# A change to a kernel

A Trainium2 kernel in raw Bass. Each change is traced through the code before it is run; then its result is given, and at the end why.

## The inputs

From the reference program:

~~~python
D_MODEL = 1024
BATCH = 1
SEQ = 1024
DEPTH = 1
D_CONV = D_MODEL
CONV_A_WIDTH = 31
D_RNN = 1536
N_RNN_HEADS = 16
RNN_HEAD_DIM = D_RNN // N_RNN_HEADS
CONV_B_WIDTH = 4
LRU_C = 8.0
D_FF = 4 * D_MODEL
EPS = 1e-6
SPLITS = (D_CONV, D_CONV, D_RNN, D_RNN, D_MODEL, D_MODEL)
D_IN = sum(SPLITS)
CHUNK = 64
GROUP_W = 512
N_GROUPS = 3
D_MIX = N_GROUPS * GROUP_W
H_A = 4
DH_A = GROUP_W // H_A
CONV_K = 4
POOL_WINDOWS = (2, 4, 8, 16)
N_POOL = len(POOL_WINDOWS)
DC_B = GROUP_W // N_POOL
H_C = 4
DH_C = GROUP_W // H_C
N_MEM = 256
_SIZES = (2 * GROUP_W, GROUP_W, GROUP_W, GROUP_W, 2 * H_A, GROUP_W, GROUP_W, GROUP_W, GROUP_W)
N_IN = sum(_SIZES)
_OFFS = tuple(int(v) for v in np.cumsum(_SIZES)[:-1])
_drawn_inputs = setup_inputs
def setup_inputs(seed=0):
    out = dict(first_inputs(seed))
    for name, value in second_inputs(seed + 1).items():
        if name != "x":
            out[name + "_2"] = value
    return out
def setup_inputs(seed=0):
    import zlib
    import numpy as np
    out = dict(_drawn_inputs(seed))
    spreads = {}
    factors = {'g_mix': 4.681,
     'conv_a_b': 3.622,
     'ln_g': 16.255,
     'ln_b': 26.858,
     'b_rg_a': 8.0,
     'b_rg_x': 8.0,
     'g_mlp': 3.041,
     'conv_b_2': 40.015,
     'mem_norm_g_2': 8.0,
     'mlstm_norm_g_2': 4.378,
     'pool_scale_2': 4.824}
    for name, (base, spread) in spreads.items():
        noise = np.random.default_rng([zlib.crc32(name.encode()), seed]).standard_normal(out[name].shape)
        drawn = base * np.exp(spread * noise) if base else spread * noise
        out[name] = __import__('jax').numpy.asarray(drawn.astype(out[name].dtype))
    for name, factor in factors.items():
        out[name] = (out[name] * factor).astype(out[name].dtype)
    return out
~~~

## The kernel

This version passes the check below. Parts that the changes do not touch are left out, as marked.

~~~python
import concourse.bass as bass
from concourse import mybir
from contextlib import ExitStack
F32 = mybir.dt.float32
F32R = mybir.dt.float32r
ALU = mybir.AluOpType
ACT = mybir.ActivationFunctionType
P = 128
HALF = 512
KB = 1024
SEQ = 1024
D = 1024
D_RNN = 1536
HEADS, HEAD = 16, 96
TAPS_A, TAPS_B = 31, 4
# ... lines 16 to 21 left out
TAPS_C = 4
# ... lines 23 to 25 left out
DT = D // P
# ... lines 27 to 36 left out
ROWS = sum(n for _, n in PARAMS)
assert ROWS == 4 * P
NG, GT = D_RNN // (3 * P), 3
NR = D_RNN // P
# ... lines 41 to 43 left out
NP, PAIR = NT // 2, 2 * P
PAD_A, PAD_B, PAD_C, PAD_U = TAPS_A - 1, TAPS_B - 1, TAPS_C - 1, 16
SCALE = float(HD) ** -0.5
class Points:
# ... lines 48 to 60 left out
    def at(self, *point):
        if self.rehearsing and point not in self.known:
            return next(iter(self.sems.values())), 0
        sem, value = self.known[point]
        return self.sems[sem], value
    def now(self, sem, back=0):
        return self.sems[sem], self.count[sem] - back
# ... lines 68 to 70 left out
    def wait_ge(self, sem, value):
        if self.past.get(id(sem), 0) < value:
            self.engine.wait_ge(sem, value)
            self.past[id(sem)] = value
# ... lines 75 to 83 left out
        before, self.names[i] = self.names[i], name
        return i, before
def build_program(nc, A, out):
    ctx = ExitStack()
    with ctx:
# ... lines 89 to 96 left out
        def sb(name, where, offset, shape, dt=F32):
            n = 4
            for s in shape[1:]:
                n *= s
            assert region[where] + offset + n <= ends[where], name
            return nc.alloc_sbuf_tensor_at(name, shape, dt, offset=region[where] + offset)
# ... lines 103 to 105 left out
        cut = lambda half: slice(half * HALF, (half + 1) * HALF)
        par = sb("par", "const", 0, [P, ROWS])
# ... lines 108 to 113 left out
        small = sb("small", "const", 4896, [P, 192])
# ... lines 115 to 122 left out
        offsets, row = {}, 0
# ... lines 124 to 126 left out
        C = lambda name, j: par[:, offsets[name] + j:offsets[name] + j + 1]
        CH = lambda name, j: parh[:, offsets[name] + j:offsets[name] + j + 1]
# ... lines 129 to 136 left out
        blocks, number = [], {}
# ... lines 138 to 146 left out
        EARLY, STAGED = 2, 5
        MIX = [("ya", 0), ("ya", 1), ("ya", 2), ("sa", 5), ("ya", 3), ("sa", 6), ("ya", 4), ("sa", 7), ("ya", 5), ("ya", 6), ("ya", 7)]
        FIRST = [("xb", 0, 0), ("gb", 0, 0), ("gb", 0, 1)]
        for kind, g, t in FIRST + [("xb", 0, 1), ("xb", 0, 2)]:
# ... lines 151 to 170 left out
        for kind, j in [("sa", j) for j in range(STAGED)] + MIX:
# ... lines 172 to 215 left out
        def weight_views(k):
            _, kt, cols = blocks[k]
            n = kt * cols
            return (whi[k % 3][:, 0:n].rearrange("p (k c) -> p k c", k=kt),
# ... lines 220 to 226 stand in the diff
        yb = [sb(f"yb{j}", "y", 4096 * j, [P, SEQ]) for j in range(DT)]
        o = 0
        xb_in = sb("xb_in", "g", o, [P, SEQ + 32]); o += 4 * (SEQ + 32)
        v = [sb(f"v{t}", "g", o + 4096 * t, [P, SEQ]) for t in range(GT)]; o += 4096 * GT
# ... lines 231 to 234 left out
        nsp8 = small[:, 144:144 + NR]
        def gate_pieces(g, n):
            w = (A["w_rg_a"][0], A["w_rg_x"][0])[n]
            for a, c in PAIRS:
                for q in range(4):
                    r0, r1 = max(q * HEAD, a * P), min((q + 1) * HEAD, (a + 1) * P)
                    c0, c1 = max(q * HEAD, c * P), min((q + 1) * HEAD, (c + 1) * P)
                    if r0 < r1 and c0 < c1:
# ... lines 243 to 256 stand in the diff
        xcols = [sb(f"xcols{n}", "g", 64 * KB + 2048 * n, [P, HALF]) for n in range(2)]
        squares = [sb(f"squares{n}", "g", 68 * KB + 2048 * n, [P, HALF]) for n in range(2)]
        h2 = pair("h2", "g", 0, DT)
        factor = sb("factor", "g", 64 * KB, [P, SEQ])
        tmp = [sb(f"tmp{n}", "g", 68 * KB + 2048 * n, [P, HALF]) for n in range(2)]
        ff = pair("ff", "h", 0, DT)
        GG, GF2 = small[:, 64:72], gcol[:, :].rearrange("p (j n) -> p j n", n=2)
        g_final, norm_g = (par[:, offsets[n]:offsets[n] + DT] for n in ("g_final", "norm_g_2"))
        mem_in = sb("mem_in", "g", 24 * KB, [P, NM, D])
        mem_sq = sb("mem_sq", "g", 32 * KB, [P, D])
        mn = pair("mn", "g", 8 * KB, DT, N_MEM)
        km = sb("km", "g", 0, [P, NH, N_MEM])
        vm = sb("vm", "g", 4 * KB, [P, NM, GROUP])
        sqm = [sb(f"sqm{n}", "g", 36 * KB + 4096 * n, [P, SEQ]) for n in range(2)]
        square_sum = [sb(f"square_sum{n}", "g", 44 * KB + 4096 * n, [P, SEQ]) for n in range(2)]
        tmp2 = [sb(f"tmp_2_{n}", "g", 72 * KB + 2048 * n, [P, HALF]) for n in range(4)]
        h3 = pair("h3", "h", 0, DT)
        y1 = x1
        row = [sb(f"row{n}", "g", (8 + 17 + 8) * KB + 4096 * n, [P, SEQ]) for n in range(5)]
        R = lambda n: row[n][0:NH, :]
        chunks = lambda n: row[n][0:NH, :].rearrange("p (c t) -> p c t", t=P)
        bias = small[:, 80:82]
        mm4, mp4 = small[0:NH, 84:92], small[0:NH, 92:100]
# ... lines 280 to 282 left out
        uw = [sb(f"uw{n}", "g", 8 * KB + 4224 * n, [P, PAD_U + SEQ]) for n in range(3)]
        zb = sb("zb", "g", 8 * KB + 4224 * 3, [P, SEQ])
        yp = pair("yp", "g", 25 * KB, NH)
        qc = sb("qc", "g", 8 * KB, [P, SEQ])
        zc = sb("zc", "g", 12 * KB, [P, SEQ])
        pr = [sb(f"pr{n}", "g", 16 * KB + 2048 * n, [P, 2, N_MEM]) for n in range(NT // 2)]
# ... lines 289 to 295 left out
        both = lambda p: slice(p * PAIR, (p + 1) * PAIR)
# ... lines 297 to 327 left out
        points = Points({n: ctx.enter_context(nc.semaphore(n)) for n in signals}
                        | {f"{n}_landed": ctx.enter_context(nc.semaphore(f"{n}_landed")) for n in landings})
        up, at, now = points.up, points.at, points.now
        place = {}
        def sync(sp):
            w = Once(sp)
            loaded = [0]
            def landed(name, *point):
                return up(f"{name}_landed", *point, by=16)
            def ahead(k):
                while loaded[0] <= min(k + 1, last_block):
                    i = loaded[0]
                    loaded[0] += 1
                    pieces, kt, cols = blocks[i]
                    view = raw[i % 2][:, 0:kt * cols].rearrange("p (k c) -> p k c", k=kt)
                    if i >= 2:
                        w.wait_ge(*at("w", i - 2))
                    if i == number["gates"]:
                        w.wait_ge(*at("cleared"))
                    for n, ((c0, c1), src) in enumerate(pieces):
                        point = [("raw", i)] if n == len(pieces) - 1 else []
                        sp.dma_start(view[:, :, c0:c1], src).then_inc(*landed(f"raw{i % 2}", *point))
            def load_x(half, j):
                sp.dma_start(x_in[:, j:j + 2, cut(half)], x_t[:, j:j + 2, cut(half)]).then_inc(*landed(f"x{half}_{j}", ("x_in", j, half)))
            def load_gates(g):
                for n in range(2):
# ... lines 354 to 357 left out
                    for m, (dst, src) in enumerate(pieces):
                        point = [("gate_w", g, n)] if m == len(pieces) - 1 else []
                        sp.dma_start(dst, src).then_inc(*landed(f"gate{n}", *point))
            for j in range(0, DT, 2):
                load_x(0, j)
            sp.dma_start(ident[:], A["ident"]).then_inc(*landed("ident", ("ident",)))
            sp.dma_start(par[:], A["par"]).then_inc(*landed("par", ("par_in",)))
            ahead(0)
            for j in range(0, DT, 2):
                load_x(1, j)
# ... lines 368 to 376 stand in the diff
                    spill(2 * g - 2)
                    spill(2 * g - 1)
                ahead(number["yb", g, 3] + 1)
            w.wait_ge(*at(f"vg{NG - 1}_lo", GT - 1, 1))
            w.wait_ge(*at("gate", NG - 1, GT - 1, 1, 1))
            for j in range(KEPT):
                w.wait_ge(*at("spilled", j))
                sp.dma_start(uc[j][:], uc_dram[j]).then_inc(*landed(f"uc{j}", ("reloaded", j)))
            ahead(number["ya", DT - 1] + 3)
            for j in range(DT):
                ahead(number["wo", j] + 2)
                for half in range(2):
                    if j:
                        w.wait_ge(*at("x1", j - 1, half))
                    else:
                        w.wait_ge(*at("un_lo", DT - 1, 1))
                        w.wait_ge(*at("mixed", DT - 1, 1))
                    sp.dma_start(xcols[half][:], x_t[:, j, cut(half)]).then_inc(
                        *landed(f"xc{half}", ("xcols", j, half)))
            ahead(number["w1", FC - 1, DT - 1] + 2)
            w.wait_ge(*at("w1", FC - 1, DT - 1, 1))
            sp.dma_start(mem_in[:], A["mem_2"][0].rearrange("(t p) d -> p t d", p=P)).then_inc(*landed("mem", ("mem_in",)))
            ahead(number["kv", 2 * NH - 1] + 2)
            sp.dma_start(bias[0:NH, 0:1], A["b_gates_2"][:, 0:NH].rearrange("l n -> n l")).then_inc(*landed("bias"))
            sp.dma_start(bias[32:32 + NH, 0:1], A["b_gates_2"][:, NH:2 * NH].rearrange("l n -> n l")).then_inc(
                *landed("bias", ("bias",)))
            ahead(number["gates"] + 2)
            w.wait_ge(*at("m_row"))
            sp.dma_start(rows_dram[0], R(1)).then_inc(*landed("row_out"))
            w.wait_ge(*at("nb_row"))
            sp.dma_start(rows_dram[1], R(4)).then_inc(*landed("row_out"))
            sp.dma_start(mp_dram, mp4).then_inc(*landed("row_out", ("rows_out",)))
            w.wait_ge(*at("rows_out"))
            sp.dma_start(mprev[:].rearrange("p (h c) -> p h c", h=NH), mp_dram.partition_broadcast(P)).then_inc(
                *landed("mp", ("mprev",)))
            sp.dma_start(rcnt[:], A["rcnt"]).then_inc(*landed("rcnt", ("rcnt",)))
            for g in range(NH):
                ahead(number["za", g] + 2)
                w.wait_ge(*at("za_gate", g, 1))
                sp.dma_start(sz_dram[g], work[g % 2][:, 0:SEQ]).then_inc(*landed(f"sz_out{g % 2}", ("sz_out", g)))
            w.wait_ge(*at("za", NH - 1, 1))
            for p in range(NP):
                sp.dma_start(mb[:, :, both(p)], rows_dram[0, :, both(p)].partition_broadcast(P)).then_inc(*landed(f"mb{p}", ("mb", p)))
                sp.dma_start(nb[:, :, both(p)], rows_dram[1, :, both(p)].partition_broadcast(P)).then_inc(*landed(f"nb{p}", ("nb", p)))
            ahead(last_block)
            def gate_load(p):
# ... lines 423 to 425 left out
                sp.dma_start(sz[:, :, both(p)], sz_dram[:, :, both(p)].rearrange("h p t -> p h t")).then_inc(
                    *landed(f"sz_in{p}", ("sz", p)))
            def store(t):
                w.wait_ge(*at("x3", t))
                sp.dma_start(out_rows[:, t, :], x3[t % 2][:]).then_inc(*landed(f"out{t % 2}", ("stored", t)))
            for c in range(NT):
                if c % 2 == 0:
                    gate_load(c // 2)
                if c == 0:
                    sp.dma_start(last_raw[:], w_out2[0:GROUP, 3 * PAIR:4 * PAIR].rearrange("(k p) c -> p k c", p=P)).then_inc(
                        *landed("last", ("last_raw",)))
                    sp.dma_start(grow[:], A["final_norm_g_2"].partition_broadcast(P)).then_inc(*landed("gain", ("gain",)))
# ... lines 438 to 444 left out
        def tensor(pe):
# ... lines 446 to 460 left out
            def block_product(k, name, right, right_name, half, c=0, kt=DT, k0=0, stop=True, used=True):
# ... lines 462 to 464 left out
                cs = slice(c * P, (c + 1) * P)
# ... lines 466 to 488 left out
            def x_sums(half):
                b = bank("x_sums", half)
                w.wait_ge(*at("x_total", DT - 1, half))
                for q in range(4):
                    last = pe.matmul(b[:, q:q + 1], x_total[half][:, q * P:(q + 1) * P], ones[:, 0:1], start=True, stop=True)
                last.then_inc(*up("pe_done", ("x_sum", half)))
            def x_spread(half):
# ... lines 496 to 504 stand in the diff
                        hi, lo = weight_views(k)
                        w.wait_ge(*at("w", k))
                        point = [(*key, half)] + ([("used", k)] if half else []) if n == DT - 1 else None
                        three_products(b[:], (hi[:, n, :], lo[:, n, :]), (h[0][n][:, cut(half)], h[1][n][:, cut(half)]), n == 0, point)
            def gate_tile(g, c):
                rows_ = [a for a, cc in PAIRS if cc == c]
                for n in range(2):
                    w.wait_ge(*at("gate_w", g, n))
                    for half in range(2):
                        b = bank("gate", g, c, n, half)
                        for m, a in enumerate(rows_):
# ... lines 516 to 518 left out
                        last.then_inc(*up("pe_done", ("gate", g, c, n, half)))
            def conv_blocks(j):
                block(("va", j), h, "h")
                block(("ga", j), h, "h")
# ... lines 523 to 531 stand in the diff
            for g in range(NG):
                for t in range(1 if g else 2, GT):
                    block(("gb", g, t), h, "h")
                if g + 1 < NG:
# ... lines 536 to 544 left out
                else:
# ... lines 546 to 550 left out
                    for j in range(EARLY):
                        block(("sb", j), h, "h")
                for c4 in range(4):
                    add_block(("yb", g, c4), vg, f"vg{g}", GT)
            sum_users = ring.names[4:]
            ring.names, ring.turn = ring.names[:4], 0
            def mean_sum(j):
                w.wait_ge(*(at("reloaded", j) if j < KEPT else at("uc", j)))
                for half in range(2):
                    if j == 0:
                        w.wait_ge(*at("free", *sum_users[half]))
                    sum_into(mean_banks[half], j, uc[j][:, cut(half)], ("mean_sum", j, half))
            for j in range(EARLY, DT):
# ... lines 564 to 787 left out
        def scalar(act):
            w = Once(act)
            split = [0]
            def ahead(k):
                while split[0] <= min(k, last_block):
                    i = split[0]
                    split[0] += 1
                    raw_, hi, _ = weight_tiles(i)
                    w.wait_ge(*at("raw", i))
                    if i >= 3:
                        w.wait_ge(*at("used", i - 3))
                    act.activation(hi, raw_, ACT.Copy).then_inc(*up("w_hi_done", ("w_hi", i)))
            def did(*point):
                return up("act_done", *point)
            def bank(*name):
                return banks[place[name]]
            def split_hi(name, hi, source, scale=1.0):
                act.activation(hi, source, ACT.Copy, scale=scale).then_inc(*did(name))
# ... lines 806 to 830 stand in the diff
                for half in halves:
                    w.wait_ge(*at("xb", g, t, half))
                    w.wait_ge(*(at("xb_conv", j - 1) if j else at("xb_pad")))
                    act.activation(xb_in[:, PAD_B + half * HALF:PAD_B + (half + 1) * HALF], bank("xb", g, t, half)[:], ACT.Identity,
                                   bias=C("b_in", Z_XB // P + j)).then_inc(*did(("xb_in", j, half), ("free", "xb", g, t, half)))
                if 1 in halves:
                    ahead(number["xb", g, t] + 3)
            def gb_tile(g, t, halves=(0, 1)):
# ... lines 839 to 848 left out
                w.wait_ge(*now("act_done"))
                if t:
                    w.wait_ge(*(at("gelu", j - 1)))
                elif g:
                    w.wait_ge(*at(f"vg{g - 1}_lo", GT - 1, 1))
                act.activation(T1[:], G[t][:], ACT.Square, scale=2.0 * 0.044715 ** 0.5).then_inc(*did(("G_square", j)))
                w.wait_ge(*at("G_cubic", j))
                act.activation(T1[:], T1[:], ACT.Tanh, scale=2.0 * 0.7978845608028654).then_inc(*did(("G_tanh", j)))
            def gate_tile(g, c):
# ... lines 858 to 876 left out
                    act.activation(bank("gate", g, c, 0, half)[:], T1[:, cut(half)], ACT.Exp, scale=nsp8[:, j:j + 1],
                                   bias=nsp8[:, j:j + 1]).then_inc(*did(("a_square", j, half)))
                w.wait_ge(*now("act_done"))
# ... lines 880 to 897 stand in the diff
                    act.activation(b[:], b[:], ACT.Tanh, bias=CH("b_in", Z_GA // P + j), scale=0.5).then_inc(*did(("ga_tanh", j, half)))
                ahead(number["ga", j] + 3)
            def sb_tile(j):
# ... lines 901 to 905 left out
            def sa_tile(j):
                for half in range(2):
                    w.wait_ge(*at("sa", j, half))
                    w.wait_ge(*(at("mixed", j - STAGED, half) if j >= STAGED else at("uc", DT - 1)))
                    w.wait_ge(*at("yb", NG - 1, 3, 1, 1))
                    act.activation(sa[j][:, cut(half)], bank("sa", j, half)[:], ACT.Tanh, bias=CH("b_in", Z_SA // P + j),
                                   scale=0.5).then_inc(*did(("sa_tanh", j, half), ("free", "sa", j, half)))
                ahead(number["sa", j] + 3)
            w.wait_ge(*at("par"))
# ... lines 915 to 923 left out
            w.wait_ge(*at("lam_min"))
            act.activation(small[:, 32:32 + NR], small[:, 16:16 + NR], ACT.Exp).then_inc(*did(("lam_exp",)))
            for g in range(NG):
# ... lines 927 to 947 stand in the diff
                    ahead(number["yb", g, c4] + 3)
            for j in range(EARLY, DT):
                sb_tile(j)
            for j in range(DT):
                for half in range(2):
                    at_sq = 2 * j + half
                    w.wait_ge(*at("centred", j, half))
                    w.wait_ge(*(at("var_sum", (at_sq - 4) // 2, half) if at_sq >= 4 else at("yb", NG - 1, 3, 1, 1)))
                    act.activation(sq[at_sq % 4][:], uc[j][:, cut(half)], ACT.Square).then_inc(*did(("sq", j, half)))
# ... lines 957 to 962 left out
            for half in range(2):
                for j in range(DT + 1):
                    if j < DT:
# ... lines 966 to 968 left out
                        elif half:
                            w.wait_ge(*at("silu", DT - 2 + j, 0))
                        act.activation(mean_banks[j % 2][:], uc[j][:, cut(half)], ACT.Tanh, bias=CH("ln_b", j), scale=0.5).then_inc(
                            *did(("z_tanh", j, half)))
                        w.wait_ge(*now("act_done"))
                        act.activation(uc[j][:, cut(half)], uc[j][:, cut(half)], ACT.Identity, bias=CH("ln_b", j), scale=0.5).then_inc(
                            *did(("z_half", j, half)))
                    if j:
                        w.wait_ge(*at("silu", j - 1, half))
                        split_hi(("un_hi", j - 1, half), un[0][j - 1][:, cut(half)], uc[j - 1][:, cut(half)])
                    if (half, j) in SA_AT_SILU:
                        sa_tile(2 + SA_AT_SILU.index((half, j)))
            def split_mix(j):
                w.wait_ge(*at("mixed", j, 1))
                w.wait_ge(*at("sa", DT - 1, 1))
# ... lines 984 to 996 left out
            for j in range(DT):
                ahead(number["wo", j] + 2)
                for half in range(2):
# ... lines 1000 to 1002 left out
                    if j:
                        w.wait_ge(*(at("square_total", j - 1, half) if j > 1 else at("mixed", DT - 1, 1)))
                        act.activation(squares[half][:], x1[j][:, cut(half)], ACT.Square).then_inc(*did(("squares", j, half)))
                    else:
                        w.wait_ge(*at("var", half))
                        act.activation(sum_banks[half][:], x1[j][:, cut(half)], ACT.Square).then_inc(*did(("squares", j, half)))
            def stat_square(j):
                w.wait_ge(*at("x2", j, 1))
                w.wait_ge(*(at("square_sums", j - 2) if j >= 2 else at("w1", FC - 1, DT - 1, 1)))
                to = sqm[j % 2] if j else square_sum[0]
                act.activation(to[:], x1[j][:], ACT.Square).then_inc(*did(("sqm", j)))
            for f in range(FC):
                for j in range(DT):
# ... lines 1016 to 1020 left out
                    for half in range(2):
                        t = tmp[half]
                        w.wait_ge(*at("relu", f, j, half))
                        act.activation(t[:], t[:], ACT.Square).then_inc(*did(("relu_square", f, j, half)))
                        w.wait_ge(*now("act_done"))
                        w.wait_ge(*(at("w2", f - 1, DT - 1, 1) if f else at("wo", DT - 1, 1)))
                        split_hi(("ff_hi", f, j, half), ff[0][j][:, cut(half)], t[:])
                for j in range(DT):
# ... lines 1029 to 1031 left out
                    if f == FC - 1 and j in (1, 2):
                        w.wait_ge(*at("mem_in"))
                        w.wait_ge(*now("act_done"))
                        act.activation(mem_sq[:], mem_in[:, j - 1, :], ACT.Square, accum_out=stat[:, 15 + j:16 + j]).then_inc(
# ... lines 1036 to 1071 left out
            w.wait_ge(*now("act_done"))
# ... lines 1073 to 1075 left out
            w.wait_ge(*now("act_done"))
            act.activation(R(3), R(3), ACT.Ln, bias=1.0).then_inc(*did(("f_ln",)))
            for g in range(NH):
                ahead(number["u", g] + 2)
                for half in range(2):
                    w.wait_ge(*at("u", g, half))
                    w.wait_ge(*(at("pooled_lo", g - 1) if g else at("u_clear")))
                    act.activation(uw[0][:, PAD_U + half * HALF:PAD_U + (half + 1) * HALF], bank("u", g, half)[:], ACT.Copy).then_inc(
# ... lines 1084 to 1102 left out
            for g in range(NH):
# ... lines 1104 to 1109 left out
                for tp in range(NT // 2):
                    scores = bank("scores", g, tp)[:].rearrange("p (q m) -> p q m", q=2)
                    top, total = small[:, 100 + 4 * tp:102 + 4 * tp], small[:, 102 + 4 * tp:104 + 4 * tp]
# ... lines 1113 to 1115 left out
                    act.activation(pr[tp][:, 0, :], scores[:, 0, :], ACT.Exp, bias=top[:, 0:1], scale=SCALE,
                                   accum_out=total[:, 0:1]).then_inc(*did(("exp", g, tp, 0)))
                    act.activation(pr[tp][:, 1, :], scores[:, 1, :], ACT.Exp, bias=top[:, 1:2], scale=SCALE,
                                   accum_out=total[:, 1:2]).then_inc(*did(("exp", g, tp, 1), ("free", "scores", g, tp)))
# ... lines 1120 to 1136 left out
            for j in range(2 * NH):
                to = (q_all if j < NH else k_all)[:, j % NH, :]
                ahead(number["qk", j] + 2)
                for half in range(2):
                    w.wait_ge(*at("qk", j, half))
                    w.wait_ge(*(at("qk_conv", j - 1) if j else at("qk_pad")))
                    act.activation(work[0][:, PAD_C + half * HALF:PAD_C + (half + 1) * HALF], bank("qk", j, half)[:], ACT.Copy).then_inc(
# ... lines 1144 to 1146 left out
                act.activation(work[1][:, PAD_C:PAD_C + SEQ], to, ACT.Tanh).then_inc(*did(("qk_tanh", j)))
# ... lines 1148 to 1202 left out
            def back(c):
# ... lines 1204 to 1211 left out
                act.activation(sqs[:], o_all[:, :, tok], ACT.Square).then_inc(*did(("sqs", c)))
# ... lines 1213 to 1216 left out
                act.activation(dens[:], dens[:], ACT.Square, scale=2.0 * EPS ** 0.5).then_inc(*did(("dens", c)))
# ... lines 1218 to 1227 left out
            def multiply_out(t):
                for m in range(2):
# ... lines 1230 to 1232 left out
                    act.activation(x3[t % 2][:, m * HALF:(m + 1) * HALF], b[:], ACT.Copy).then_inc(*did(("x3_copy", t, m)))
                    w.wait_ge(*now("act_done"))
                    act.activation(b[:], b[:], ACT.Square, accum_out=part[:, t, m:m + 1]).then_inc(
# ... lines 1236 to 1264 left out
        def vector(dve):
            w = Once(dve)
            split = [0]
            def ahead(k):
                while split[0] <= min(k, last_block):
                    i = split[0]
                    split[0] += 1
                    raw_, hi, lo = weight_tiles(i)
                    w.wait_ge(*at("w_hi", i))
                    if i >= 3:
                        w.wait_ge(*at("used", i - 3))
                    dve.tensor_tensor(lo, raw_, hi.bitcast(F32), ALU.subtract).then_inc(*up("w_lo_done", ("w", i)))
            def did(*point):
                return up("dve_done", *point)
            def own():
                w.wait_ge(*now("dve_done"))
            def bank(*name):
                return banks[place[name]]
            def split_lo(name, lo, value, hi, *more):
                dve.tensor_tensor(lo, value, hi.bitcast(F32), ALU.subtract).then_inc(*did(name, *more))
            def scaled_lo(name, lo, value, scale, hi, *more):
                dve.scalar_tensor_tensor(lo, value, scale, hi.bitcast(F32), ALU.mult, ALU.subtract).then_inc(*did(name, *more))
# ... lines 1287 to 1294 left out
            def x_totals(half):
                total = x_total[half]
                for j in range(1, DT):
# ... lines 1298 to 1304 stand in the diff
                w.wait_ge(*at("x_sum", half))
                dve.tensor_scalar(stat[:, columns], bank("x_sums", half)[:, 0:4], 1.0 / D, EPS, ALU.mult, ALU.add).then_inc(
                    *did((f"x{half}_mean",), ("free", "x_sums", half)))
                inverse(columns, f"x{half}")
            def h_tiles(half, follow=()):
                b = bank("x_scale", half)
                w.wait_ge(*at("x_scale", half))
                for j in range(DT + 1):
                    if j < DT:
                        if half or j >= 4:
                            w.wait_ge(*(at("h_lo", j - 4, half) if j >= 4 else at("h_lo", j + 4, 0)))
                        dve.scalar_tensor_tensor(x_z[j % 4][:], x_in[:, j, cut(half)], C("g_mix", j), b[:], ALU.mult, ALU.mult).then_inc(
                            *did(("x_z", j, half), *([("free", "x_scale", half)] if j == DT - 1 else [])))
# ... lines 1318 to 1329 stand in the diff
            dve.memset(xb_in[:, 0:PAD_B], 0.0).then_inc(*did(("xb_pad",)))
            for n in range(2):
                dve.memset(u_in[n][:, 0:PAD_A], 0.0).then_inc(*did(*([("u_pad",)] if n else [])))
            x_factors(1)
            h_tiles(1)
            def xb_tile(g, t):
                j = g * GT + t
                ahead(number["xb", g, t] + 3)
                w.wait_ge(*at("xb_in", j, 1))
                if g:
                    w.wait_ge(*at("gate", g - 1, 1 if t == 0 else 2, 1, 1))
                for m in range(TAPS_B):
                    weight, source = C("conv_b_w", m * NR + j), xb_in[:, m:m + SEQ]
                    own()
                    if m == 0:
                        dve.tensor_scalar(v[t][:], source, weight, C("conv_b_b", j), ALU.mult, ALU.add).then_inc(*did())
                    else:
                        point = [("rnn_in", g, t), ("xb_conv", j)] if m == TAPS_B - 1 else []
                        dve.scalar_tensor_tensor(v[t][:], source, weight, v[t][:], ALU.mult, ALU.add).then_inc(*did(*point))
# ... lines 1349 to 1356 left out
            def gate_tile(g, c):
# ... lines 1358 to 1368 left out
                own()
                dve.tensor_tensor(T3[:], T1[:], T3[:], ALU.mult).then_inc(*did())
                own()
# ... lines 1372 to 1395 stand in the diff
                    for c in range(2):
                        for half in range(2):
                            j = c4 * 2 + c
                            to, b = yb[j][:, cut(half)], bank("yb", g, c4, c, half)
                            w.wait_ge(*at("yb", g, c4, c, half))
                            points_ = [("yb_sum", g, j, half), ("free", "yb", g, c4, c, half)]
                            if g == 0:
                                dve.tensor_copy(to, b[:]).then_inc(*did(*points_))
                            else:
# ... lines 1405 to 1418 stand in the diff
                    dve.scalar_tensor_tensor(to, bank("ga", j, half)[:], 1.0, to, ALU.add, ALU.mult).then_inc(
                        *did(("conv_in", j, half), ("free", "ga", j, half)))
                ahead(number["ga", j] + 3)
                started[0] = j + 1
            def mix_gate(j):
                for half in range(2):
                    w.wait_ge(*at("sb_tanh", j, half))
                    w.wait_ge(*at("yb_sum", NG - 1, j, half))
                    dve.scalar_tensor_tensor(yb[j][:, cut(half)], bank("sb", j, half)[:], 1.0, yb[j][:, cut(half)], ALU.add,
                                             ALU.mult).then_inc(*did(("m", j, half), ("free", "sb", j, half)))
# ... lines 1429 to 1433 left out
            lam = par[:, offsets["lam"]:offsets["lam"] + NR]
            la, lb, lc, ld = (small[:, 16 * n:16 * n + NR] for n in range(4))
# ... lines 1436 to 1455 left out
            own()
            dve.scalar_tensor_tensor(la, ld, 2.0, la, ALU.mult, ALU.add).then_inc(*did())
            own()
# ... lines 1459 to 1464 stand in the diff
                    taps(4)
                if g + 1 < NG:
                    taps(8)
                    conv_input(2 * g)
# ... lines 1469 to 1477 left out
                    conv_input(2 * g + 1)
# ... lines 1479 to 1485 left out
                else:
# ... lines 1487 to 1489 left out
                    conv_input(2 * g)
# ... lines 1491 to 1493 left out
                    conv_input(2 * g + 1)
                    for j in range(EARLY):
# ... lines 1496 to 1535 left out
            def mix(j, half):
# ... lines 1537 to 1539 left out
                dve.scalar_tensor_tensor(sa[j][:, cut(half)], sa[j][:, cut(half)], 1.0, b[:], ALU.add, ALU.mult).then_inc(
                    *did(("free", "ya", j, half)))
                own()
                dve.tensor_tensor(yb[j][:, cut(half)], yb[j][:, cut(half)], sa[j][:, cut(half)], ALU.add).then_inc(
# ... lines 1544 to 1562 left out
            for j in range(DT):
                ahead(number["wo", j] + 2)
                for half in range(2):
# ... lines 1566 to 1571 left out
                    if j:
                        total = sum_banks[half] if j < DT - 1 else squares[half]
                        w.wait_ge(*at("squares", j, half))
                        dve.tensor_tensor(total[:], sum_banks[half][:], squares[half][:], ALU.add).then_inc(*did(("square_total", j, half)))
# ... lines 1576 to 1645 left out
            for c in range(2 * NH):
                if c == 1:
# ... lines 1648 to 1654 left out
                    dve.tensor_tensor(small[:, 72:80], stat[:, 0:8], stat[:, 0:8], ALU.mult).then_inc(*did())
                    own()
                    dve.tensor_tensor(stat[:, 8:16], stat[:, 8:16], small[:, 72:80], ALU.mult).then_inc(*did())
# ... lines 1658 to 1675 left out
            dve.scalar_tensor_tensor(R(2), R(2), 0.0, R(3), ALU.min, ALU.subtract).then_inc(*did())
# ... lines 1677 to 1682 left out
            dve.tensor_tensor(R(0), R(0), R(3), ALU.subtract).then_inc(*did(("x_row",)))
# ... lines 1684 to 1696 left out
            dve.scalar_tensor_tensor(R(4), R(3), -1.0, R(1), ALU.mult, ALU.subtract).then_inc(*did(("nb_row",)))
            def silu2(to, scratch, b, points_):
                dve.scalar_tensor_tensor(to, scratch, 1.0, b, ALU.add, ALU.mult).then_inc(*did(*points_))
            def add_blocks(key, before):
                for c4 in range(4):
                    ahead(number[key, c4] + 2)
                    for c in range(2):
                        for half in range(2):
                            j, b = c4 * 2 + c, bank(key, c4, c, half)
                            w.wait_ge(*at(key, c4, c, half))
# ... lines 1707 to 1712 left out
            for g, window in enumerate(WINDOWS):
# ... lines 1714 to 1731 left out
                dve.scalar_tensor_tensor(uw[src][:, PAD_U:], uw[src][:, PAD_U:], 1.0 / window, uw[0][:, PAD_U:], ALU.mult,
                                         ALU.subtract).then_inc(*did(("pooled", g)))
# ... lines 1734 to 1753 left out
            for g in range(NH):
                ahead(number["qc", g] + 2)
                for tp in range(NT // 2):
                    scores = bank("scores", g, tp)[:].rearrange("p (q m) -> p q m", q=2)
                    top, total = small[:, 100 + 4 * tp:102 + 4 * tp], small[:, 102 + 4 * tp:104 + 4 * tp]
# ... lines 1759 to 1765 left out
                    dve.reciprocal(total, total).then_inc(*did())
                    own()
                    for q in range(2):
                        dve.tensor_scalar(pr[tp][:, q, :], pr[tp][:, q, :], total[:, q:q + 1], None, ALU.mult).then_inc(
# ... lines 1770 to 1789 left out
            for j in range(2 * NH):
                to = (q_all if j < NH else k_all)[:, j % NH, :]
                ahead(number["qk", j] + 2)
                w.wait_ge(*at("qk_copy", j, 1))
                for m in range(TAPS_C):
                    weight, source = CH("conv_w_2", m * 2 * NH + j), work[0][:, m:m + SEQ]
                    if m == 0:
                        dve.tensor_scalar(to, source, weight, CH("conv_b_2", j), ALU.mult, ALU.add).then_inc(*did())
                    else:
                        own()
                        dve.scalar_tensor_tensor(to, source, weight, to, ALU.mult, ALU.add).then_inc(
                            *did(*([("qk_conv", j)] if m == TAPS_C - 1 else [])))
                w.wait_ge(*at("qk_tanh", j))
                dve.scalar_tensor_tensor(to, work[1][:, PAD_C:PAD_C + SEQ], 1.0, to, ALU.add, ALU.mult).then_inc(*did(("qk_silu", j)))
                if j >= NH:
                    own()
                    dve.tensor_scalar(to, to, SCALE, None, ALU.mult).then_inc(*did(("k_scaled", j)))
# ... lines 1807 to 1824 left out
            def front(c):
# ... lines 1826 to 1828 left out
                if c % 2 == 0:
                    cs, ends_ = slice(c, c + 2), mb[:, :, c * P + P - 1:(c + 2) * P:P]
                    dve.tensor_tensor(w_view[:, :, cs], xc_view[:, :, cs], ends_, ALU.subtract).then_inc(*did(("w_arg", p)))
                    w.wait_ge(*at("mprev"))
                    dve.tensor_tensor(a_view[:, :, cs], mp_view[:, :, cs], ends_, ALU.subtract).then_inc(*did(("a_arg", p)))
# ... lines 1834 to 1970 left out
~~~

## The check

Each version is built for the chip and then run in the instruction-level simulator with its race detector on. The run must end, and the outputs must be finite and agree with the reference within bounds. A version can fail by a data race, a semaphore race, a deadlock, NaN or inf, wrong values, a read of memory that it has not written, or a refusal by the build. The simulator fills memory that was never written with NaN and refuses most reads of bytes that still belong to an earlier tile.

## Change 1, to the kernel above

~~~diff
--- before.py
+++ after.py
@@ -220,7 +220,7 @@
                     wlo[k % 3][:, 0:n].rearrange("p (k c) -> p k c", k=kt))
         x_t = A["x_t"].rearrange("(j p) t -> p j t", p=P)
         x_in = sb("x_in", "y", 0, [P, DT, SEQ])
-        x_sq = [sb(f"x_sq{n}", "g", 48 * KB + 2048 * n, [P, HALF]) for n in range(4)]
+        x_sq = [sb(f"x_sq{n}", "g", (48 if n < 4 else 60) * KB + 2048 * n, [P, HALF]) for n in range(DT)]
         x_z = [sb(f"x_z{n}", "g", 56 * KB + 2048 * n, [P, HALF]) for n in range(4)]
         x_total = [sb(f"x_total{half}", "g", 64 * KB + 2048 * half, [P, HALF]) for half in range(2)]
         h = pair("h", "h", 0, DT)
@@ -243,14 +243,20 @@
                         yield (gate_w[n][r0 - a * P:r1 - a * P, PAIRS.index((a, c)), c0 - c * P:c1 - c * P],
                                w[4 * g + q, r0 - q * HEAD:r1 - q * HEAD, c0 - q * HEAD:c1 - q * HEAD])
         KEPT = DT - 2
-        acc = [sb(f"acc{n}", "g", o + 4096 * n, [P, SEQ]) for n in range(2)]; o += 2 * 4096
-        u_in = [sb(f"u_in{n}", "g", o + 4224 * n, [P, PAD_A + SEQ + 2]) for n in range(2)]
+        NE, NO = (TAPS_A + 1) // 2, TAPS_A // 2
+        evens = sb("evens", "g", o, [P, HALF + 4])
+        odds = sb("odds", "g", o + 2080, [P, HALF])
+        both_ = sb("both", "g", o + 2080 + 2048, [P, HALF])
+        pairs_ = sb("pairs", "g", o + 2080 + 4096, [P, HALF + NE])
+        tap_sums = small[:, 0:NO * DT].rearrange("p (i j) -> p i j", j=DT)
+        conv_at = o + 8288
+        u_in = [sb(f"u_in{n}", "g", conv_at + 4224 * n, [P, PAD_A + SEQ + 2]) for n in range(2)]
         uc_dram = nc.dram_tensor("uc_dram", (KEPT, P, SEQ), F32).ap()
-        uc = [sb(f"uc{j}", "g", 4096 * j, [P, SEQ]) for j in range(KEPT)] + acc
+        uc = [sb(f"uc{j}", "g", 4096 * j, [P, SEQ]) for j in range(KEPT)] + [u[:, 0:SEQ] for u in u_in]
         un = ([sb(f"un_hi{j}", "g", 32 * KB + 4096 * j, [P, SEQ], F32R) for j in range(DT)],
-              [sb(f"un_lo{j}", "g", 4096 * j if j < KEPT else o - 4096 * (DT - j), [P, SEQ], F32R) for j in range(DT)])
+              [sb(f"un_lo{j}", "g", 4096 * j if j < KEPT else conv_at + 4224 * (j - KEPT), [P, SEQ], F32R) for j in range(DT)])
         sq = [sb(f"sq{n}", "g", 32 * KB + 2048 * n, [P, HALF]) for n in range(4)]
-        sa_buf = [sb(f"sa{n}", "g", at_, [P, SEQ]) for n, at_ in enumerate((24 * KB, 28 * KB, 64 * KB, o, o + 4224))]
+        sa_buf = [sb(f"sa{n}", "g", at_, [P, SEQ]) for n, at_ in enumerate((24 * KB, 28 * KB, 64 * KB, o, o + 4096))]
         sa = [sa_buf[j % STAGED] for j in range(DT)]
         mx = pair("mx", "h", 0, DT)
         x1 = [sb(f"x1_{j}", "y", 4096 * j, [P, SEQ]) for j in range(DT)]
@@ -368,9 +374,9 @@
             sp.dma_start(mask[:], A["mask"]).then_inc(*landed("mask", ("mask",)))
             ahead(number["xb", 0, 2] + 3)
             def spill(j):
-                ahead(number["va", j + 2] + 4)
+                ahead(number["va", j + 2] + 1)
                 w.wait_ge(*at("uc", j))
-                sp.dma_start(uc_dram[j], acc[j % 2][:]).then_inc(*landed(f"spill{j % 2}", ("spilled", j)))
+                sp.dma_start(uc_dram[j], u_in[j % 2][:, 0:SEQ]).then_inc(*landed(f"spill{j % 2}", ("spilled", j)))
             for g in range(NG):
                 load_gates(g)
                 if g:
@@ -496,9 +502,11 @@
                 w.wait_ge(*at("ident"))
                 w.wait_ge(*at(f"x{half}"))
                 spread(0, half, "x_scale")
-            def blocks_together(keys, half):
+            def blocks_together(keys, half, between=()):
                 together = [bank(*key, half) for key in keys]
                 for n in range(DT):
+                    if n in (2, 4) and between:
+                        between[n // 2 - 1](1)
                     w.wait_ge(*at("h_lo", n, half))
                     for key, b in zip(keys, together):
                         k = number[key]
@@ -523,9 +531,7 @@
             x_sums(0)
             x_spread(0)
             blocks_together(FIRST[:2], 0)
-            blocks_together(FIRST[2:], 0)
-            x_sums(1)
-            x_spread(1)
+            blocks_together(FIRST[2:], 0, (x_sums, x_spread))
             blocks_together(FIRST, 1)
             for t in range(1, GT):
                 block(("xb", 0, t), h, "h")
@@ -806,25 +812,25 @@
             def root(columns, name):
                 w.wait_ge(*at(f"{name}_mean"))
                 act.activation(stat[:, columns], stat[:, columns], ACT.Sqrt).then_inc(*did((f"{name}_root",)))
-            def x_squares(half):
-                for j in range(DT):
-                    w.wait_ge(*at("x_in", j // 2 * 2, half))
-                    if half or j >= 4:
-                        w.wait_ge(*(at("x_total", max(j - 4, 1), half) if j >= 4 else at("x_total", j + 4, 0)))
-                    act.activation(x_sq[j % 4][:], x_in[:, j, cut(half)], ACT.Square).then_inc(*did(("x_square", j, half)))
+            def x_square(j, half):
+                w.wait_ge(*at("x_in", j // 2 * 2, half))
+                if half:
+                    w.wait_ge(*at("x_total", max(j, 1), 0))
+                act.activation(x_sq[j][:], x_in[:, j, cut(half)], ACT.Square).then_inc(*did(("x_square", j, half)))
             def h_tiles(half):
                 for j in range(DT):
                     w.wait_ge(*at("x_z", j, half))
                     split_hi(("h_hi", j, half), h[0][j][:, cut(half)], x_z[j % 4][:])
+                    if half == 0:
+                        x_square(j, 1)
             w.wait_ge(*at("ones"))
             act.activation(small[:, 0:8], ones[:], ACT.Sqrt).then_inc(*did(("table",)))
-            x_squares(0)
-            ahead(0)
+            for j in range(DT):
+                x_square(j, 0)
+            ahead(1)
             root(slice(0, 4), "x0")
-            ahead(1)
             h_tiles(0)
             ahead(2)
-            x_squares(1)
             root(slice(4, 8), "x1")
             def xb_tile(g, t, halves=(0, 1)):
                 j = g * GT + t
@@ -880,18 +886,21 @@
                 act.activation(T1[:], T1[:], ACT.Tanh, scale=sp4[:, j:j + 1], bias=sp4[:, j:j + 1]).then_inc(*did(("a_tanh", j)))
                 w.wait_ge(*at("free", "gate", g, c, 0, 1))
                 act.activation(T1[:], T1[:], ACT.Sqrt, scale=0.25).then_inc(*did(("keep", j)))
+                if c == 2:
+                    conv_values(2 * g + 1)
                 w.wait_ge(*at("lru", j))
                 if g:
                     w.wait_ge(*at("yb", g - 1, 3, 1, 1))
                 split_hi((f"vg{g}_hi", c), vg[0][c][:], T1[:])
-            def conv_input(j):
+            def conv_values(j):
                 n = j % 2
                 for half in range(2):
                     w.wait_ge(*at("va", j, half))
-                    w.wait_ge(*(at("u_pad") if j < 2 else at("uc", j - 2)))
+                    w.wait_ge(*(at("u_pad") if j < 2 else at("spilled", j - 2)))
                     act.activation(u_in[n][:, PAD_A + half * HALF:PAD_A + (half + 1) * HALF], bank("va", j, half)[:], ACT.Identity,
                                    bias=CH("b_in", Z_VA // P + j), scale=0.5).then_inc(*did(("va_half", j, half), ("free", "va", j, half)))
                 ahead(number["va", j] + 3)
+            def conv_gates(j):
                 for half in range(2):
                     b = bank("ga", j, half)
                     w.wait_ge(*at("ga", j, half))
@@ -927,21 +936,23 @@
                 for t in range(1 if g else 2, GT):
                     gb_tile(g, t)
                 if g + 1 < NG:
-                    conv_input(2 * g)
+                    conv_values(2 * g)
+                    conv_gates(2 * g)
                     gate_tile(g, 0)
                     gate_tile(g, 1)
                     xb_tile(g + 1, 0)
                     gate_tile(g, 2)
-                    conv_input(2 * g + 1)
+                    conv_gates(2 * g + 1)
                     xb_tile(g + 1, 1)
                     xb_tile(g + 1, 2)
                     gb_tile(g + 1, 0)
                 else:
                     gate_tile(g, 0)
                     gate_tile(g, 1)
-                    conv_input(2 * g)
+                    conv_values(2 * g)
+                    conv_gates(2 * g)
                     gate_tile(g, 2)
-                    conv_input(2 * g + 1)
+                    conv_gates(2 * g + 1)
                     for j in range(EARLY):
                         sb_tile(j)
                 for c4 in range(4):
@@ -1298,7 +1309,7 @@
                     w.wait_ge(*at("x_square", j, half))
                     if j > 1:
                         own()
-                    dve.tensor_tensor(total[:], x_sq[0][:] if j == 1 else total[:], x_sq[j % 4][:], ALU.add).then_inc(
+                    dve.tensor_tensor(total[:], x_sq[0][:] if j == 1 else total[:], x_sq[j][:], ALU.add).then_inc(
                         *did(("x_total", j, half)))
             def x_factors(half):
                 columns = slice(half * 4, half * 4 + 4)
@@ -1318,12 +1329,12 @@
                     if j:
                         w.wait_ge(*at("h_hi", j - 1, half))
                         split_lo(("h_lo", j - 1, half), h[1][j - 1][:, cut(half)], x_z[(j - 1) % 4][:], h[0][j - 1][:, cut(half)])
+            x_totals(0)
+            ahead(0)
+            x_factors(0)
+            ahead(1)
             w.wait_ge(*at("par_in"))
             dve.tensor_scalar(parh[:], par[:], 0.5, None, ALU.mult).then_inc(*did(("par",)))
-            x_totals(0)
-            x_factors(0)
-            ahead(0)
-            ahead(1)
             h_tiles(0)
             ahead(2)
             x_totals(1)
@@ -1372,24 +1383,52 @@
                 dve.tensor_tensor_scan(T1[:], T2[:], T3[:], 0.0, ALU.mult, ALU.add).then_inc(*did(("scan", j)))
                 own()
                 dve.tensor_tensor(T1[:], T1[:], G[c][:], ALU.mult).then_inc(*did(("lru", j), ("gated", g, c)))
+                if c == 2:
+                    ahead(number["va", 2 * g + 1] + 3)
                 taps(2)
                 w.wait_ge(*at(f"vg{g}_hi", c))
                 split_lo((f"vg{g}_lo", c, 0), vg[1][c][:], T1[:], vg[0][c][:], (f"vg{g}_lo", c, 1))
             tap = [0, 0]
             started = [0]
+            LAST = 3 * NE
             def taps(n):
-                while n and tap[0] < started[0]:
-                    j, m = tap
-                    to, weight, source = uc[j] if j >= KEPT else acc[j % 2], C("conv_a_w", m * DT + j), u_in[j % 2][:, m:m + SEQ]
-                    own()
-                    if m == 0:
-                        if j >= 2:
-                            w.wait_ge(*at("spilled", j - 2))
-                        dve.tensor_scalar(to[:], source, weight, C("conv_a_b", j), ALU.mult, ALU.add).then_inc(*did())
-                    else:
-                        dve.scalar_tensor_tensor(to[:], source, weight, to[:], ALU.mult, ALU.add).then_inc(
-                            *did(*([("uc", j)] if m == TAPS_A - 1 else [])))
-                    tap[:] = (j, m + 1) if m + 1 < TAPS_A else (j + 1, 0)
+                n *= 1.75
+                while n > 0 and tap[0] < started[0]:
+                    j, s = tap
+                    u, out_, i, kind = u_in[j % 2], u_in[j % 2][:, 0:SEQ], (s - 1) // 3, (s - 1) % 3
+                    weight = lambda m: C("conv_a_w", m * DT + j)
+                    w.wait_ge(*now("dve_done", 0 if s in (0, 1, LAST + 1, LAST + 3) else 1))
+                    if s == 0:
+                        dve.tensor_tensor(pairs_[:, 0:HALF + NE - 1], u[:, 1:2 * (HALF + NE - 1):2], u[:, 2:2 * (HALF + NE - 1) + 1:2],
+                                          ALU.add).then_inc(*did())
+                    elif s > LAST:
+                        if s == LAST + 1:
+                            dve.scalar_tensor_tensor(out_[:, 0::2], evens[:, 0:HALF], C("conv_a_b", j), odds[:], ALU.add, ALU.add).then_inc(
+                                *did())
+                        elif s == LAST + 2:
+                            dve.tensor_tensor(both_[:], both_[:], evens[:, 1:HALF + 1], ALU.subtract).then_inc(*did())
+                        else:
+                            dve.tensor_tensor(out_[:, 1::2], both_[:], odds[:], ALU.subtract).then_inc(*did(("uc", j)))
+                    elif kind == 0:
+                        source = u[:, 2 * i:2 * (HALF + i) + 1:2]
+                        if i == 0:
+                            dve.tensor_scalar(evens[:, 0:HALF + 1], source, weight(0), None, ALU.mult).then_inc(*did())
+                        else:
+                            dve.scalar_tensor_tensor(evens[:, 0:HALF + 1], source, weight(2 * i), evens[:, 0:HALF + 1], ALU.mult,
+                                                     ALU.add).then_inc(*did())
+                    elif kind == 1 and i < NO:
+                        source = u[:, 2 * i + 1:2 * (HALF + i):2]
+                        if i == 0:
+                            dve.tensor_scalar(odds[:], source, weight(1), None, ALU.mult).then_inc(*did())
+                        else:
+                            dve.scalar_tensor_tensor(odds[:], source, weight(2 * i + 1), odds[:], ALU.mult, ALU.add).then_inc(*did())
+                    elif kind == 2:
+                        source, total = pairs_[:, i:HALF + i], tap_sums[:, i, j:j + 1] if i < NO else weight(2 * i)
+                        if i == 0:
+                            dve.tensor_scalar(both_[:], source, total, C("conv_a_b", j), ALU.mult, ALU.add).then_inc(*did())
+                        else:
+                            dve.scalar_tensor_tensor(both_[:], source, total, both_[:], ALU.mult, ALU.add).then_inc(*did())
+                    tap[:] = (j, s + 1) if s < LAST + 3 else (j + 1, 0)
                     n -= 1
             def yb_blocks(g):
                 for c4 in range(4):
@@ -1405,14 +1444,17 @@
                                 w.wait_ge(*at("yb_sum", g - 1, j, half))
                                 dve.tensor_tensor(to, to, b[:], ALU.add).then_inc(*did(*points_))
                             taps(0 if not c4 and (g == NG - 1 or not half) else 1)
+                        if g == NG - 1 and c4 == 0:
+                            mix_gate(c)
                     ahead(number["yb", g, c4] + 3)
-                    if g == NG - 1 and c4 == 0:
-                        for j in range(EARLY):
-                            mix_gate(j)
             def conv_input(j):
                 while tap[0] <= j - 2:
                     taps(1)
                 ahead(number["va", j] + 3)
+                if j >= 2:
+                    w.wait_ge(*at("spilled", j - 2))
+                    for edge in (slice(0, PAD_A), slice(PAD_A + SEQ, PAD_A + SEQ + 2)):
+                        dve.memset(u_in[j % 2][:, edge], 0.0).then_inc(*did())
                 for half in range(2):
                     to = u_in[j % 2][:, PAD_A + half * HALF:PAD_A + (half + 1) * HALF]
                     w.wait_ge(*at("ga_tanh", j, half))
@@ -1459,6 +1501,9 @@
             dve.tensor_scalar(sp4[:, 0:NR], la, LRU_C / 2, None, ALU.mult).then_inc(*did())
             dve.tensor_scalar(nsp4[:, 0:NR], la, -LRU_C / 2, None, ALU.mult).then_inc(*did())
             dve.tensor_scalar(nsp8, la, -LRU_C, None, ALU.mult).then_inc(*did(("decay",)))
+            own()
+            tap_pairs = par[:, offsets["conv_a_w"]:offsets["conv_a_w"] + 2 * NO * DT].rearrange("p (i k j) -> p i k j", k=2, j=DT)
+            dve.tensor_tensor(tap_sums, tap_pairs[:, :, 0, :], tap_pairs[:, :, 1, :], ALU.add).then_inc(*did())
             for g in range(NG):
                 for t in range(1 if g else 2, GT):
                     gb_tile(g, t)
~~~

### Trace

1. The hunks in order.
 - `x_sq` goes from 4 to 8 tiles in "g"; n=4..7 sit at 68 to 76 KB.
 - `acc` becomes `evens`, `odds`, `both_`, `pairs_`; `u_in` moves to `conv_at`; the last two `uc`, the last two `un_lo` and `sa_buf[4]` move; `tap_sums` lies over `small[:, 0:120]`.
 - `spill` sends `u_in[j % 2][:, 0:SEQ]` and runs less far ahead.
 - `blocks_together` gets `between`, which issues `x_sums(1)` and `x_spread(1)` at n=2 and n=4.
 - ScalarE: `x_square` is interleaved with `h_tiles(0)`; `conv_input` is split into `conv_values` and `conv_gates`.
 - VectorE: `x_totals` indexing, start order, the `taps` rewrite, `mix_gate` placement, two edge memsets in `conv_input` for j >= 2, and the `tap_sums` add.

2. Scratch sizes. `evens` is 516*4 = 2064 B, inside 2080. `odds` and `both_` are 2048 B each, so `pairs_` begins at o+6176 and ends at 6176 + 528*4 = 8288, which is exactly `conv_at`. `sa_buf[3]` and `sa_buf[4]` cover o to o+8192, below `conv_at`. Nothing overlaps here. `u_in` moves up by 96 bytes.

3. `x_sq` reuse. Do the squares of half 1 overwrite squares of half 0 before they are added? `w.wait_ge(*at("x_total", max(j, 1), 0))` precedes each half-1 write, and total j is the one that reads `x_sq[j]`; `x_sq[0]` is read at j=1. That wait closes it. The owner of 68 to 76 KB in "g" depends partly on lines 231 to 234, which are left out.

4. `between`. TensorE at n=2 waits for `("x_total", 7, 1)`. VectorE reaches `x_totals(1)` after `h_tiles(0)`, whose `x_z` slots depend on `h_lo` and `h_hi`, and whose only wait on TensorE is for `x_scale` of half 0, from `x_spread(0)`, issued before `blocks_together`. ScalarE emits the half-1 squares within `h_tiles(0)` and needs only half-0 totals and the `x_in` loads for them. No cycle is seen.

5. Algebra of `taps`. With pairs[k] = u[2k+1] + u[2k+2], `both_[n]` is the bias plus the sum over i of (w[2i]+w[2i+1])*pairs[n+i]. Subtracting `evens[n+1]`, the sum of w[2i]u[2(n+1+i)], and `odds[n]`, the sum of w[2i+1]u[2(n+i)+1], leaves the odd output. For i=15, `total` is w[30] alone, and the extra w[30]*u[2(n+16)] cancels against the last term of `evens[n+1]`. Does `tap_sums` have the right rows? `p (i k j)` with k=2, j=DT pairs taps 2i and 2i+1, so yes.

6. Waits inside `taps`. The depth is 0 for s = 0, 1, 49 and 51, otherwise 1. Steps s=1, 4, 7 accumulate in `evens`, three apart, so one outstanding instruction is never the previous writer. At s=47 (kind 1, i=15) nothing is issued; s=48 with depth 1 still requires the previous `both_` write at s=45, with only s=46 outstanding. At s=49 everything is complete before `out_[:, 0::2]` overwrites `u`. At s=50 the still outstanding s=49 shares no written bytes. The order holds.

7. Which columns of `u` are read? `u_in` has PAD_A + SEQ + 2 = 30 + 1024 + 2 = 1056 columns.
 - s=0: the second operand is `u[:, 2:2 * (HALF + NE - 1) + 1:2]`, that is 2:1055:2, with 527 elements, the last being column 1054.
 - s=46: `u[:, 2 * i:2 * (HALF + i) + 1:2]` with i=15 is 30:1055:2, with 513 elements, again ending at 1054.
 - The old taps read `m:m + SEQ`, m at most 30, ending at column 1053.
 So column 1054 is a new read.

8. Who writes column 1054? For j >= 2, `for edge in (slice(0, PAD_A), slice(PAD_A + SEQ, PAD_A + SEQ + 2))` zeroes 0..29 and 1054..1055. For j = 0 and 1 that branch is skipped by `if j >= 2`. The only printed clear is `dve.memset(u_in[n][:, 0:PAD_A], 0.0)`, columns 0..29. ScalarE `conv_values` and VectorE `conv_input` write `PAD_A + half * HALF` to `PAD_A + (half + 1) * HALF`, columns 30..1053. Column 1054 of both buffers is left without a printed writer on the first trip.

9. Could an earlier tile have left finite bytes there? `sa_buf[2]` at 64 KB must stay clear of `un_lo[6]` at `conv_at`, since both are live while ya is formed; that puts `conv_at` at 68 KB = 69632 or more. Column 1054 of `u_in[1]` lies at `conv_at` + 4224 + 4216, so at 78072 or above. The early tiles shown in "g" end at 76 KB = 77824 (`x_sq[7]`); `x_total` and `x_z` end lower. None reaches it. The mem, kv and row tiles of the second program come later. The previous version never read this column, so no unseen line needed to write it.

10. Consequence. The first read is at s=0: `pairs_[:, 526]` takes u[1053] + u[1054], with u[1054] holding the fill value. At i=15 `pairs_[:, 15:527]` uses it, and `evens[512]` gets it too. The cancellation of step 5 needs a finite number; with NaN, `both_[511]` minus `evens[512]` stays NaN, so output column 1023 of tiles 0 and 1 would be NaN too.

11. Spill and reuse. `conv_values(j)` and the edge memsets both wait for `("spilled", j - 2)`, and `spill` waits for `("uc", j)`, so in-place output is sent before it is overwritten. `tap_sums` follows `own()` after the last decay write; whether it overlaps `sp4` is in lines left out.

12. Weighing. The buffers, waits and algebra otherwise hold. The read of column 1054 of `u_in` for j < 2 comes in the first convolution instruction, on every schedule, before any writer exists. The likely first failure is a read of memory that was never written; NaN is its symptom further on.

Verdict before the run: it reads memory that it has not written, or goes out of bounds (chance of passing: 6 in 100).

### Result

The version read memory that it had not written, or went out of bounds.

~~~text
RuntimeError: Attempt to read data for sbuf tensor u_in0_134 (id: 91) accessed memory that's partially uninitialized
~~~

## Trying a fix

Steps 7 and 8 found this fault. The message's `u_in0_134` is `u_in[0]`, likely as read by `pairs_` at s=0, with column 1054 unwritten. The start-up clear must cover columns 1054 and 1055 of both buffers before `("u_pad",)`, as `conv_input` already does for j >= 2.

~~~diff
--- before.py
+++ after.py
@@ -1341,4 +1341,5 @@
             dve.memset(xb_in[:, 0:PAD_B], 0.0).then_inc(*did(("xb_pad",)))
             for n in range(2):
+                dve.memset(u_in[n][:, PAD_A + SEQ:], 0.0).then_inc(*did())
                 dve.memset(u_in[n][:, 0:PAD_A], 0.0).then_inc(*did(*([("u_pad",)] if n else [])))
             x_factors(1)
~~~

Both buffers get finite tails before `u_pad`, and step s=0 waits for every earlier `dve_done` increment, so the read is ordered and the cancellation holds. Two counted memsets are added and no space. The remaining risk is a hidden second fault: `conv_values(2 * g + 1)` waits for a spill that needs enough convolution steps issued before VectorE waits for `vg{g}_hi`, or `tap_sums` meets a left-out tile in `small`. Chance of passing: 80 in 100.

The patched version passed the check.

The run confirms that clearing columns 1054 and 1055 before `u_pad` cures the fault. The fix's "must cover columns 1054 and 1055" asks for more than is needed: no printed slice reads column 1055, and the clear of column 1054 has only to be complete before step s=0 reads it, since `u_pad` guards the ScalarE writes to columns 30 to 1053. The two risks in the forecast rested on left-out lines, and neither the spill wait nor `tap_sums` failed the check. The patched version was not run on a chip. The patch adds two memsets on VectorE and gives up no part of the change. The printed lines show no other place to mend.

## Why change 1 failed

The rule, that a VectorE instruction may not read memory never written, comes from the check and the message. The old taps ended at column 1053, which protected the passing kernel. A zero contributes nothing, since column 1054 enters only as w[30]·u[1054], added and then subtracted.

Whether a chip is harmed is unclear. Moderate leftover bytes would cancel up to rounding, while NaN, inf or very large ones would spoil output column 1023 of tiles 0 and 1.

The trace in hindsight. The forecast before the change was right. Steps 7 and 8 decided it and hold: the 527 and 513 elements recount correctly. Two slips did not bear on the verdict. Step 1 names only `sa_buf[4]` as moving, but `sa_buf[3]` moves too, since `o` no longer grows by `2 * 4096`. Step 2's "Nothing overlaps here" is false: `sa_buf[3]` and `sa_buf[4]` lie over the four scratch tiles, and the wait for `("uc", DT - 1)` in `sa_tile` keeps them apart in time. Step 9 rested partly on left-out lines, since the value of `o` is not printed. It also followed only `u_in[1]` (78072 or above). The column in `u_in[0]`, the buffer read first, lies at `conv_at` + 4216, so 73848 or above by that step's bound, which alone would not clear `x_sq[7]`, ending at 77824. The message settles that doubt for `u_in[0]`. The NaN in step 10 was not seen, because the run stopped at the read.

To carry over. When a convolution is rewritten into strided or paired reads, recount the last column of each new slice against every writer on the first use of each buffer, especially where a clear stands under a condition such as `if j >= 2`. A term that cancels algebraically still reads its bytes.
